# A change to a kernel

A Trainium2 kernel in raw Bass. Each change is traced through the code before it is run; then its result is given, and at the end why.

## The inputs

From the reference program:

~~~python
D_MODEL = 1024
BATCH = 1
SEQ = 1024
DEPTH = 2
PE_DIM = 256
HEAD_DIM = 64
ROPE_THETA = 10000.0
ATT_WIDTH = 3 * D_MODEL // 8
ATT_HEADS = ATT_WIDTH // HEAD_DIM
Q_RANK = D_MODEL // 4
IDX_HEADS = 8
IDX_DIM = 64
TOPK_MAX = 256
Q_BLOCK = 128
RWKV_WIDTH = 3 * D_MODEL // 8
RWKV_HEADS = RWKV_WIDTH // HEAD_DIM
DECAY_RANK = 64
ICLR_RANK = 64
GATE_RANK = 128
GN_EPS = 64e-5
POOL_WINDOWS = (2, 4, 8, 16)
POOL_WIDTH = D_MODEL - ATT_WIDTH - RWKV_WIDTH
POOL_GROUP = POOL_WIDTH // len(POOL_WINDOWS)
A_SIZES = (Q_RANK, HEAD_DIM, HEAD_DIM, IDX_DIM, IDX_HEADS)
B_SIZES = (RWKV_WIDTH, RWKV_WIDTH, RWKV_WIDTH, DECAY_RANK, ICLR_RANK, GATE_RANK)
A_COLS = sum(A_SIZES)
B_COLS = sum(B_SIZES)
N_IN = A_COLS + B_COLS + POOL_WIDTH
MIX_WIDTH = ATT_WIDTH + RWKV_WIDTH + POOL_WIDTH
D_FF = 4 * D_MODEL
ALPHA = (2 * DEPTH) ** 0.25
BETA = (8 * DEPTH) ** -0.25
LN_EPS = 1e-5
RMS_EPS = 1e-6
kernel_name = 'hymba_dsa_rwkv7_pool_deepnorm'
~~~

The reference program's inputs, by name, type and shape:

~~~text
x: float32 [1, 1024, 1024]
p: float32 [2, 1, 1024, 256]
positions: int32 [1, 1024]
ln_emb_g: float32 [1024]
ln_emb_b: float32 [1024]
w_in: float32 [2, 1024, 2120]
w_uq: float32 [2, 256, 384]
w_uqi: float32 [2, 256, 512]
attn_norm_g: float32 [2, 384]
rwkv_mu: float32 [2, 1408]
rwkv_w0: float32 [2, 384]
rwkv_w2: float32 [2, 64, 384]
rwkv_a0: float32 [2, 384]
rwkv_a2: float32 [2, 64, 384]
rwkv_g2: float32 [2, 128, 384]
rwkv_k_k: float32 [2, 384]
rwkv_k_a: float32 [2, 384]
rwkv_r_k: float32 [2, 6, 64]
rwkv_lnx_g: float32 [2, 384]
rwkv_lnx_b: float32 [2, 384]
pool_w: float32 [2, 4, 64, 64]
pool_scale: float32 [2, 256]
w_out: float32 [2, 1024, 1024]
ln1_g: float32 [2, 1024]
ln1_b: float32 [2, 1024]
mlp_w1: float32 [2, 1024, 4096]
mlp_w2: float32 [2, 4096, 1024]
pe_proj: float32 [2, 256, 1024]
pe_gate: float32 [2, 1024, 1024]
pe_gate_b: float32 [2, 1024]
ln2_g: float32 [2, 1024]
ln2_b: float32 [2, 1024]
~~~

## The kernel

This version passes the check below. Parts that the changes do not touch are left out, as marked.

~~~python
from contextlib import ExitStack
import numpy as np
import concourse.bass as bass
from concourse import mybir
F32 = mybir.dt.float32
I32 = mybir.dt.int32
ALU = mybir.AluOpType
ACT = mybir.ActivationFunctionType
ds = bass.ds
P = 128
DM = 1024
S = 1024
DEPTH = 2
KT = DM // P
HALF = 512
NB = S // P
HD = 64
NH = 6
NP = NH // 2
IH = 8
TOPK = 256
FIRST_TOPK = TOPK // P
CH = 64
LEVELS = 5
DFF = 4096
FB = 4
ALPHA = (2 * DEPTH) ** 0.25
LN_EPS = 1e-5
RMS_EPS = 1e-6
GN_EPS = 64e-5
DECAY = float(np.exp(-0.5))
BIG = -1e30
TWO_PI = 2 * np.pi
# ... lines 34 to 36 left out
MAGIC = 1.5 * 2 ** 23
PI_SAFE = 3.1415925
ZW = 18
KIK, KIKSW, CQ0, CQ1, VAIW, PZ0, PZ1, WA, GL = range(9)
R0, K0, V0 = 9, 12, 15
BR, BK, BV, BW, BG = 0, 3, 6, 9, 10
B_OF = {WA: BW, GL: BG, **{R0 + i: BR + i for i in range(3)}, **{K0 + i: BK + i for i in range(3)},
        **{V0 + i: BV + i for i in range(3)}}
PCOL = {}
# ... lines 46 to 50 left out
NPAR = _n
CC = {}
# ... lines 53 to 58 left out
NC2 = 4 * P + 2 * P + LEVELS * P + CH
RING = 4
GAP = 2
N_WOUT, N_GATE, N_MLP = KT, KT + GAP, FB * 2 * KT
W_LAYER = ZW + N_WOUT + N_GATE + N_MLP
MLP0 = ZW + N_WOUT + N_GATE
GAP_SLOTS = [(MLP0 - 1 - i) % RING for i in range(GAP)]
assert W_LAYER % RING == 0 and MLP0 % RING == 0
def mix_plan():
    z = iter(range(5, ZW))
    plan = [("z", i) for i in range(4)] + [("iq", FIRST_TOPK), ("q", 0), ("z", 4), ("vt", 0)]
    left = ZW - 5
    for b in range(FIRST_TOPK, NB):
        plan += [("lg", b), ("att", b - 2)]
        if b + 1 < NB:
            plan.append(("iq", b + 1))
        plan.append(("q", b - 1))
        n = -(-left // (NB - b))
        left -= n
        plan += [("z", next(z)) for _ in range(n)]
        plan.append(("topk", b))
    plan += [("att", NB - 2), ("q", NB - 1), ("att", NB - 1), ("rms", 0)]
    return plan
ATT_ORDER = [("s", 0), ("s", 1), ("pt", 0), ("pt", 1), ("pv", 0), ("s", 2), ("pv", 1), ("s", 3),
# ... lines 83 to 93 left out
    def before(self, turn, use):
        return turn * self.n + (self.at[use] + 1)
    def written(self, turn, use):
        return turn * self.n_full + (self.at_full[use] + 1)
    def read(self, turn, use):
        return turn * self.n + (self.at[use] + 2)
def trunk(nc, xT, pT, pos, w_in, w_uq, w_lr, w_pool, w_out, w_gate, w_pe, w_1, w_2, par, emb, con1, con2, out):
    cs_dram = nc.dram_tensor("cs_scratch", (2, P, S), F32, kind="Internal").ap()
    with ExitStack() as ctx:
        def sb(name, shape, scope=ctx, dt=F32):
            return scope.enter_context(nc.sbuf_tensor(name, shape, dt))
        def sem(name):
            return ctx.enter_context(nc.semaphore(name))
        X = sb("X", [P, KT, S])
        C1 = sb("C1", [P, NC1])
        PAR = sb("PAR", [P, NPAR])
        EMB = sb("EMB", [P, 2 * KT])
        WR = sb("WR", [P, RING, KT, P])
        def cc(name, w=P):
            return C1[:, CC[name]:CC[name] + w]
        def par_col(name, i):
            return PAR[:, PCOL[name] + i:PCOL[name] + i + 1]
        ident, block_ones, mean_ones, causal = cc("ident"), cc("block"), cc("mean"), cc("causal")
        ff = ExitStack()
        H = sb("H", [P, KT, S], ff)
        Hpad = sb("Hpad", [P, KT, S], ff)
        ff.close()
        A3 = sb("A3", [P, 3, S])
        BZ = sb("BZ", [P, 11, S])
        PZ = sb("PZ", [P, 2, S])
        KA2 = A3[:, 2, :]
        m = ExitStack()
        CT = sb("CT", [P, S], m)
        ST = sb("ST", [P, S], m)
        IK2 = sb("IK2", [P, S], m)
        VT = sb("VT", [P, NB, 72], m)
        IW = sb("IW", [P, NB, IH], m)
        UQ = sb("UQ", [P, 14, 2, P], m)
        SC = sb("SC", [P, 2, S], m)
        WK = sb("WK", [P, 2, S], m)
        R = sb("R", [P, 2, S], m)
        PB = sb("PB", [P, 2, S], m)
        PT = sb("PT", [P, 2, NB, P], m)
        QT = sb("QT", [P, 3, P], m)
        IQ = sb("IQ", [P, 4, P], m)
        T2 = sb("T2", [P, 4, P], m)
        OT = sb("OT", [P, NB, NH, HD], m)
        NM = sb("NM", [P, NB, NH], m)
        MX = sb("MX", [P, NB, NH], m)
        SM = sb("SM", [P, NB, NH], m)
        SI = sb("SI", [P, NB, NH], m)
        M8 = sb("M8", [P, 8], m)
        SS = sb("SS", [P, NB], m)
        SD = sb("SD", [P, NB], m)
        SHT = sb("SHT", [P, HALF], m)
        m.close()
        m = ExitStack()
        KK = sb("KK", [P, 3, S], m)
        KA = sb("KA", [P, 3, S], m)
        LP = sb("LP", [P, 3, S], m)
        LG = sb("LG", [P, 3, P], m)
# ... lines 155 to 157 left out
        LWA = sb("LWA", [P, 2, 3, P], pre)
        PW = sb("PW", [P, 2, P], pre)
        T1 = sb("T1", [P, S], pre)
        T3 = sb("T3", [P, S], pre)
        RSM = sb("RSM", [P, S], pre)
        PA = sb("PA", [P, S], pre)
        PC = sb("PC", [P, S], pre)
# ... lines 165 to 167 left out
        PX = sb("PX", [P, 3, 2, CH + 1], loop)
        PI = sb("PI", [P, 3, P], loop)
        AR = sb("AR", [P, 3, 2, P], loop)
        BT = sb("BT", [P, 3, P], loop)
        KTL = sb("KTL", [P, 3, P], loop)
        BH = sb("BH", [P, 3, P], loop)
        KH = sb("KH", [P, 3, P], loop)
        RHS = sb("RHS", [P, NH, P], loop)
        VTOK = sb("VTOK", [P, NH, HD], loop)
        BTOK = sb("BTOK", [P, NH, HD], loop)
        KTOK = sb("KTOK", [P, NH, HD], loop)
        AM = sb("AM", [P, NH, 4, P], loop)
        BM = sb("BM", [P, 2, NH, P], loop)
        TI = sb("TI", [P, NH, P], loop)
        TT = sb("TT", [P, NH, P], loop)
        XS = sb("XS", [P, NH, P], loop)
        WU = XS
        VS = BZ[:, BW, 0:3 * P].rearrange("p (a b) -> p a b", a=3)
        NS = BZ[:, BW, 3 * P:6 * P].rearrange("p (c a b) -> p c a b", c=2, a=3)
        GT = AM[:, 0:3, 2, :]
        MT = AM[:, 3:6, 2, :]
# ... lines 189 to 195 left out
        m.close()
        m = ExitStack()
        Y = sb("Y", [P, KT, S], m)
        PE_IN = sb("PE_IN", [P, 2, S], m)
        SQ = sb("SQ", [P, 2, HALF], m)
        STD = sb("STD", [P, 2, HALF], m)
        RST = sb("RST", [P, 2, HALF], m)
        RB = sb("RB", [P, 4, HALF], m)
        PEW = sb("PEW", [P, KT, 2, P], m)
        m.close()
        banks = [ctx.enter_context(nc.psum_tensor(f"bank{i}", [P, HALF], F32)) for i in range(4)]
        wide1 = ctx.enter_context(nc.psum_tensor("wide1", [P, 2 * HALF], F32))
        wide2 = ctx.enter_context(nc.psum_tensor("wide2", [P, 2 * HALF], F32))
        BK_ = [banks[0][:, :], banks[1][:, :], banks[2][:, :], banks[3][:, :], wide1[:, 0:HALF], wide1[:, HALF:],
               wide2[:, 0:HALF], wide2[:, HALF:]]
        WIDE = [wide1, wide2]
        NARROW = [BK_[2], BK_[3]]
        w_landed = [sem(f"w_landed{i}") for i in range(RING)]
        w_used = sem("w_used")
        par_landed, layer_landed, dup_landed, rwkv_landed, pe_landed = (
            sem(n) for n in ("par_landed", "layer_landed", "dup_landed", "rwkv_landed", "pe_landed"))
# ... lines 217 to 220 left out
        MEETS = 4
        def met_value(L, n):
            return L * (4 * MEETS) + 4 * (n + 2)
        cos_ready, cs_ready = sem("cos_ready"), sem("cs_ready")
        ln_mu, ln_xc, ln_sq, ln_sqf, ln_var, ln_std, ln_xn, ln_out = (
            sem(n) for n in ("ln_mu", "ln_xc", "ln_sq", "ln_sqf", "ln_var", "ln_std", "ln_xn", "ln_out"))
# ... lines 227 to 249 left out
        NTOP = NB - FIRST_TOPK
# ... lines 251 to 275 left out
        N_TILDE = 6
        post_uses = [[(w, i) for i in range(3) for w in ("mean", "bonus")],
                     [(w, i) for i in range(3) for w in ("var", "gate")]]
        pb = [Bank(sem(f"post_full{i}"), sem(f"post_free{i}"), post_uses[i // 2]) for i in range(4)]
        y_sq, y_rstd, bonus_in = (sem(n) for n in ("y_sq", "y_rstd", "bonus_in"))
        D_USES = (N_WOUT + KT + N_MLP) // 2
        d_full = [sem("d_full0"), None, sem("d_full2"), None]
        d_free = [sem(f"d_free{i}") for i in range(4)]
        pe_full = [sem(f"pe_full{i}") for i in range(4)]
        pe_free = [sem(f"pe_free{i}") for i in range(4)]
        gate_ready, relu_h = sem("gate_ready"), sem("relu_h")
        block = ctx.enter_context(nc.Block())
        def hs(hf):
            return slice(hf * HALF, (hf + 1) * HALF)
        def meet(e, L, n):
            e.drain().then_inc(met, 1)
            e.wait_ge(met, met_value(L, n))
            settle(e)
        def settle(e):
            e.sem_inc(passed, 1)
        def landed_per_layer(slot):
            return 16 * (W_LAYER // RING - (slot in GAP_SLOTS))
        def landed_before(i):
            return 16 * (i // RING + 1 - (i >= MLP0 and i % RING in GAP_SLOTS))
        def spread(ap, n):
            return ap.unsqueeze(1).broadcast_to([ap.shape[0], n, ap.shape[1]])
        @block.sync
        def _(e):
            e.dma_start(C1[:, :], con1).then_inc(con_landed, 16)
            e.dma_start(EMB[:, :], emb).then_inc(con_landed, 16)
            e.dma_start(BZ[:, 0, :].bitcast(I32), pos.broadcast_to([P, S])).then_inc(pos_landed, 16)
            e.dma_start(Y[:, :, :], xT).then_inc(x_landed, 16)
            e.wait_ge(cos_ready, 1)
            e.dma_start(cs_dram[0], BZ[:, 4, :]).then_inc(cs_stored, 16)
            e.dma_start(cs_dram[1], BZ[:, 5, :]).then_inc(cs_stored, 16)
            e.wait_ge(cs_stored, 32)
            def weight_block(L, i):
                e.wait_ge(w_used, L * W_LAYER + (i + 1))
                if i < ZW:
                    src = w_in[ds(L, 1), i]
                elif i < ZW + N_WOUT:
                    src = w_out[ds(L, 1), i - ZW]
                else:
                    src = w_gate[ds(L, 1), i - ZW - N_WOUT]
                e.dma_start(WR[:, i % RING, :, :], src[0]).then_inc(w_landed[i % RING], 16)
            with e.Fori(0, DEPTH) as L:
                for i in range(RING):
                    weight_block(L, i)
                e.wait_ge(met, met_value(L, -1))
                e.dma_start(PAR[:, :], par[ds(L, 1)][0]).then_inc(par_landed, 16)
                e.dma_start(CT[:, :], cs_dram[0]).then_inc(layer_landed, 16)
                e.dma_start(ST[:, :], cs_dram[1]).then_inc(layer_landed, 16)
                e.dma_start(UQ[:, :, :, :], w_uq[ds(L, 1)][0]).then_inc(layer_landed, 16)
                weight_block(L, 4)
                weight_block(L, 5)
                e.wait_ge(kik_done, L + 1)
                e.dma_start(A3[HD:P, 2, :], A3[0:HD, 2, :]).then_inc(dup_landed, 16)
                e.dma_start(IK2[0:HD, :], IK2[HD:P, :]).then_inc(dup_landed, 16)
                for i in range(6, ZW + RING):
                    weight_block(L, i)
                e.wait_ge(met, met_value(L, 0))
                e.dma_start(C2[:, :], con2).then_inc(rwkv_landed, 16)
                e.dma_start(LG[:, :, :], w_lr[ds(L, 1)][0, :, 2]).then_inc(rwkv_landed, 16)
                e.dma_start(LWA[:, :, :, :], w_lr[ds(L, 1)][0, :, 0:2]).then_inc(rwkv_landed, 16)
                e.dma_start(PW[:, :, :], w_pool[ds(L, 1)][0]).then_inc(rwkv_landed, 16)
                e.wait_ge(met, met_value(L, 2))
                e.dma_start(PE_IN[:, :, :], pT[ds(L, 1)][0]).then_inc(pe_landed, 16)
                e.dma_start(PEW[:, :, :, :], w_pe[ds(L, 1)][0]).then_inc(pe_landed, 16)
                for i in range(ZW + RING, MLP0 - GAP):
                    weight_block(L, i)
                with e.Fori(0, FB) as f:
                    for i in range(2 * KT):
                        e.wait_ge(w_used, L * W_LAYER + f * (2 * KT) + (MLP0 + i + 1))
                        src = w_1 if i < KT else w_2
                        e.dma_start(WR[:, i % RING, :, :], src[ds(L * FB + f, 1), i % KT][0])\
                         .then_inc(w_landed[i % RING], 16)
            e.wait_ge(ln_out, 16 * (1 + 2 * DEPTH))
            e.dma_start(out, X[:, :, :]).then_inc(out_stored, 16)
            e.wait_ge(out_stored, 16)
        @block.tensor
        def _(e):
            def layer_norm(u):
                for hf in range(2):
                    for kt in range(KT):
                        mm = e.matmul(BK_[4 + hf], mean_ones, Y[:, kt, hs(hf)], start=kt == 0, stop=kt == KT - 1)
                    mm.then_inc(ln_mu, 1)
                for hf in range(2):
                    for kt in range(KT):
                        n = hf * KT + kt
                        e.wait_ge(ln_sq, u * 16 + (n + 1))
                        e.matmul(BK_[6 + hf], mean_ones, SQ[:, n % 2, :], start=kt == 0, stop=kt == KT - 1)\
                         .then_inc(ln_sqf, 1)
# ... lines 368 to 377 left out
            def ring_wait(L, i):
                e.wait_ge(w_landed[i % RING], L * landed_per_layer(i % RING) + landed_before(i))
# ... lines 380 to 433 left out
                def free(bank, use):
                    e.wait_ge(rb[bank].free, rb[bank].before(T, use))
# ... lines 436 to 567 left out
            with e.Fori(0, DEPTH) as L:
# ... lines 569 to 641 left out
                        e.wait_ge(b.free, b.before(L, ("gate", i)))
                        e.matmul(BK_[2 + hf], LG[:, i, :], BZ[:, BG, hs(hf)], start=True, stop=True).then_inc(b.full, 1)
                meet(e, L, 2)
                mixed = [A3[:, i, :] for i in range(3)] + [BZ[:, BR + i, :] for i in range(3)] + \
                        [PZ[:, i, :] for i in range(2)]
                def dense(i, n, src, f=0):
                    e.wait_ge(w_landed[i % RING], L * landed_per_layer(i % RING) + f * (16 * 2 * KT // RING)
                              + landed_before(i))
                    for hf in range(2):
                        b = 2 * (n % 2) + hf
                        e.wait_ge(d_free[b], L * D_USES + f * KT + (n // 2 + 1))
                        for kt in range(KT):
                            if i == MLP0 + KT:
                                e.wait_ge(d_free[2 * (kt % 2) + hf],
                                          L * D_USES + f * KT + ((N_WOUT + KT + kt) // 2 + 2))
                            mm = e.matmul(BK_[b], WR[:, i % RING, kt, :], src(kt)[:, hs(hf)],
                                          start=kt == 0, stop=kt == KT - 1)
                        mm.then_inc((d_full[b], w_used)[hf], 1 + GAP * (hf == 1 and i == MLP0 - GAP - 1))
                for mt in range(KT):
                    dense(ZW + mt, mt, lambda kt: mixed[kt])
                for b in range(4):
                    e.wait_ge(d_free[b], L * D_USES + (N_WOUT // 2 + 1))
                layer_norm(L * 2 + 1)
                e.wait_ge(pe_landed, L * 32 + 32)
                e.wait_ge(ln_out, L * 32 + 32)
                for mt in range(KT):
                    for hf in range(2):
                        b = 2 * (mt % 2) + hf
                        e.wait_ge(pe_free[b], L * 4 + (mt // 2 + 1))
                        for kt in range(2):
                            mm = e.matmul(BK_[4 + b], PEW[:, mt, kt, :], PE_IN[:, kt, hs(hf)],
                                          start=kt == 0, stop=kt == 1)
                        mm.then_inc(pe_full[b], 1)
                    dense(ZW + N_WOUT + mt, N_WOUT + mt, lambda kt: X[:, kt, :])
                with e.Fori(0, FB) as f:
                    for i in range(2 * KT):
                        dense(MLP0 + i, N_WOUT + KT + i, lambda kt: (X if i < KT else H)[:, kt, :], f)
                for b in range(4):
                    e.wait_ge(d_free[b], L * D_USES + (D_USES + 1))
                layer_norm(L * 2 + 2)
                meet(e, L, 3)
        @block.scalar
        def _(e):
            def layer_norm(u, gain, offset):
                for n in range(2 * KT):
                    hf, kt = n // KT, n % KT
                    e.wait_ge(ln_xc, u * 16 + (n + 1))
                    if n >= 2:
                        e.wait_ge(ln_sqf, u * 16 + (n - 1))
                    e.activation(SQ[:, n % 2, :], Y[:, kt, hs(hf)], ACT.Square).then_inc(ln_sq, 1)
                for hf in range(2):
                    e.wait_ge(ln_sqf, u * 16 + KT * (hf + 1))
                    e.activation(STD[:, hf, :], BK_[6 + hf], ACT.Sqrt, bias=LN_EPS).then_inc(ln_std, 1)
                for n in range(2 * KT):
                    hf, kt = n // KT, n % KT
                    e.wait_ge(ln_xn, u * 16 + (n + 1))
                    e.activation(X[:, kt, hs(hf)], Y[:, kt, hs(hf)], ACT.Identity, bias=offset(kt), scale=gain(kt))\
                     .then_inc(ln_out, 1)
            e.wait_ge(cs_ready, 1)
            e.activation(BZ[:, 4, :], BZ[:, 7, :], ACT.Sin)
            e.activation(BZ[:, 5, :], BZ[:, 6, :], ACT.Sin, scale=cc("sgn", 1)).then_inc(cos_ready, 1)
            layer_norm(0, lambda kt: EMB[:, kt:kt + 1], lambda kt: EMB[:, KT + kt:KT + kt + 1])
            meet(e, 0, -1)
            def attention(L, b):
                n = (b + 1) * P
                for what, h in ATT_ORDER:
                    w, seq = h % 2, b * NH + h
                    if what == "s":
                        e.wait_ge(max_ready, L * (NB * NH) + (seq + 1))
                        e.activation(PB[:, w, 0:n], PB[:, w, 0:n], ACT.Exp, bias=NM[:, b, h:h + 1],
                                     scale=HD ** -0.5, accum_out=SM[:, b, h:h + 1]).then_inc(probs_ready, 1)
                    elif what == "pt":
                        e.wait_ge(wide[w].full, wide[w].written(L, (what, b, h)))
                        if seq >= 2:
                            e.wait_ge(pv_done, L * (NB * NH) + (seq - 1))
                        e.activation(PT[:, w, 0:b + 1, :], WIDE[w][:, 0:n].rearrange("p (k q) -> p k q", q=P),
                                     ACT.Copy).then_inc(wide[w].free, 1)
            def exps(t):
                sl = slice(t * P, (t + 1) * P) if isinstance(t, int) else ds(t * P, P)
                for p in range(NP):
                    e.activation(PX[:, p, :, 1:CH + 1], LP[:, p, sl].rearrange("p (c t) -> p c t", c=2), ACT.Exp,
                                 scale=-DECAY).then_inc(exps_ready, 1)
                e.activation(PI[:, :, :], LP[:, :, sl], ACT.Exp, scale=DECAY).then_inc(exps_ready, 1)
                e.activation(VS, BZ[:, BV:BV + 3, sl], ACT.Copy).then_inc(v_staged, 1)
            def rwkv_tile(T, t, more):
                sl = slice(t * P, (t + 1) * P) if isinstance(t, int) else ds(t * P, P)
                def copy(bank, use, dst, src):
                    e.wait_ge(rb[bank].full, rb[bank].written(T, use))
                    e.activation(dst, src, ACT.Copy).then_inc(rb[bank].free, 1)
                def heads(bank, w):
                    return BK_[bank][:, 0:3 * P].rearrange("p (h c) -> p h c", c=w)
# ... lines 733 to 753 left out
            with e.Fori(0, DEPTH) as L:
# ... lines 755 to 830 left out
                        e.activation(G2[:, hs(hf)], BK_[2 + hf], ACT.Sqrt, bias=GN_EPS, scale=1.0 / HD)\
                         .then_inc(b.free, 1)
                meet(e, L, 2)
                layer_norm(L * 2 + 1, lambda kt: par_col("l1g", kt), lambda kt: par_col("l1b", kt))
                for mt in range(KT):
                    for hf in range(2):
                        b = 2 * (mt % 2) + hf
                        if hf == 0:
                            e.wait_ge(d_full[b], L * D_USES + ((N_WOUT + mt) // 2 + 1))
                        else:
                            e.wait_ge(w_used, L * W_LAYER + (RING + ZW + N_WOUT + mt + 1))
                        e.activation(RB[:, b, :], BK_[b], ACT.Sigmoid, bias=par_col("gb", mt)).then_inc(gate_ready, 1)
                with e.Fori(0, FB) as f:
                    for i in range(KT):
                        for hf in range(2):
                            b = 2 * (i % 2) + hf
                            if hf == 0:
                                e.wait_ge(d_full[b], L * D_USES + f * KT + ((N_WOUT + KT + i) // 2 + 1))
                            else:
                                e.wait_ge(w_used, L * W_LAYER + f * (2 * KT) + (RING + MLP0 + i + 1))
                            e.activation(RB[:, b, :], BK_[b], ACT.Relu).then_inc(relu_h, 1)
                layer_norm(L * 2 + 2, lambda kt: par_col("l2g", kt), lambda kt: par_col("l2b", kt))
                meet(e, L, 3)
        @block.gpsimd
        def _(e):
            meet(e, 0, -1)
            def shift(tile, mu):
# ... lines 858 to 869 left out
                e.drain()
            def tilde(T, t, last=None):
                sl = slice(t * P, (t + 1) * P) if isinstance(t, int) else ds(t * P, P)
                def chunks(ap):
                    return ap.rearrange("p a (c t) -> p a c t", c=2)
# ... lines 875 to 897 left out
            def level_masks(T):
                e.wait_ge(rb[1].free, rb[1].read(T, "h5"))
                for i in range(1, LEVELS + 1):
                    if i > 2:
                        e.wait_ge(rb[1].full, rb[1].written(T, f"XO{i - 2}"))
                    mask = C2[:, 6 * P + (i - 1) * P:6 * P + i * P]
                    e.tensor_tensor(BM[:, i % 2, :, :], AM[:, :, 0, :], spread(mask, NH), ALU.mult).then_inc(masked, 1)
            with e.Fori(0, DEPTH) as L:
# ... lines 906 to 922 left out
                meet(e, L, 0)
                for j in range(2):
                    z, src, dst = PZ[:, j, :], PZ[:, j, :], PA
                    if j:
                        pass
                    for step in (1, 2) if j == 0 else (1, 2, 4, 8):
                        e.tensor_copy(dst[:, 0:step], src[:, 0:step])
                        e.tensor_tensor(dst[:, step:S], src[:, step:S], src[:, 0:S - step], ALU.add)
# ... lines 931 to 946 left out
                    tilde(L * NB + t + 1, t + 1, L * NB + t)
                level_masks(L * NB + (NB - 1))
                meet(e, L, 2)
                meet(e, L, 3)
        @block.vector
        def _(e):
            def layer_norm(u):
                for hf in range(2):
                    e.wait_ge(ln_mu, u * 2 + (hf + 1))
                    for kt in range(KT):
                        e.tensor_tensor(Y[:, kt, hs(hf)], Y[:, kt, hs(hf)], BK_[4 + hf], ALU.subtract)\
                         .then_inc(ln_xc, 1)
                for hf in range(2):
                    e.wait_ge(ln_std, u * 2 + (hf + 1))
                    e.reciprocal(RST[:, hf, :], STD[:, hf, :])
                    e.drain()
                    for kt in range(KT):
                        e.tensor_tensor(Y[:, kt, hs(hf)], Y[:, kt, hs(hf)], RST[:, hf, :], ALU.mult)\
                         .then_inc(ln_xn, 1)
            e.wait_ge(con_landed, 32)
            e.wait_ge(pos_landed, 16)
# ... lines 968 to 1060 left out
                def full(bank, use):
                    e.wait_ge(rb[bank].full, rb[bank].written(T, use))
# ... lines 1063 to 1105 left out
            with e.Fori(0, DEPTH) as L:
# ... lines 1107 to 1209 left out
                        e.tensor_tensor(BZ[:, BR + i, hs(hf)], BK_[2 + hf], LP[:, i, hs(hf)], ALU.mult)\
                         .then_inc(pb[2 + hf].free, 1)
                meet(e, L, 2)
                for mt in range(KT):
                    for hf in range(2):
                        b = 2 * (mt % 2) + hf
                        if hf == 0:
                            e.wait_ge(d_full[b], L * D_USES + (mt // 2 + 1))
                        else:
                            e.wait_ge(w_used, L * W_LAYER + (RING + ZW + mt + 1))
                        e.scalar_tensor_tensor(Y[:, mt, hs(hf)], X[:, mt, hs(hf)], ALPHA, BK_[b], ALU.mult, ALU.add)\
                         .then_inc(d_free[b], 1)
                layer_norm(L * 2 + 1)
                e.wait_ge(ln_out, L * 32 + 32)
                for mt in range(KT):
                    for hf in range(2):
                        b = 2 * (mt % 2) + hf
                        e.wait_ge(pe_full[b], L * 4 + (mt // 2 + 1))
                        e.wait_ge(gate_ready, L * 16 + (2 * mt + hf + 1))
                        e.tensor_tensor(RST[:, hf, :], RB[:, b, :], BK_[4 + b], ALU.mult).then_inc(pe_free[b], 1)
                        e.drain()
                        e.scalar_tensor_tensor(Y[:, mt, hs(hf)], X[:, mt, hs(hf)], ALPHA, RST[:, hf, :],
                                               ALU.mult, ALU.add).then_inc(d_free[b], 1)
                with e.Fori(0, FB) as f:
                    for i in range(KT):
                        for hf in range(2):
                            b = 2 * (i % 2) + hf
                            e.wait_ge(relu_h, L * (16 * FB) + f * 16 + (2 * i + hf + 1))
                            e.tensor_tensor(H[:, i, hs(hf)], RB[:, b, :], RB[:, b, :], ALU.mult).then_inc(d_free[b], 1)
                    for i in range(KT):
                        for hf in range(2):
                            b = 2 * (i % 2) + hf
                            if hf == 0:
                                e.wait_ge(d_full[b], L * D_USES + f * KT + ((N_WOUT + 2 * KT + i) // 2 + 1))
                            else:
                                e.wait_ge(w_used, L * W_LAYER + f * (2 * KT) + (RING + MLP0 + KT + i + 1))
                            e.tensor_tensor(Y[:, i, hs(hf)], Y[:, i, hs(hf)], BK_[b], ALU.add).then_inc(d_free[b], 1)
                layer_norm(L * 2 + 2)
                meet(e, L, 3)
def constants():
    i = np.arange(P)
    f = np.float32
    c1 = np.zeros((P, NC1), f)
    c1[:, CC["ident"]:CC["ident"] + P] = np.eye(P)
    c1[:, CC["block"]:CC["block"] + P] = i[:, None] // HD == i[None] // HD
    c1[:, CC["mean"]:CC["mean"] + P] = 1.0 / DM
    c1[:, CC["causal"]:CC["causal"] + P] = np.where(i[None] <= i[:, None], 0.0, BIG)
    c1[:, CC["invf"]] = f(10000.0) ** (-np.arange(0, HD, 2, dtype=f) / f(HD))[i % 32]
    c1[:, CC["sgn"]] = np.where(i % HD < HD // 2, -1.0, 1.0)
    for j in range(2):
        win = np.where(i < HD, (2, 8)[j], (4, 16)[j])
        c1[:, CC["invc"] + 16 * j:CC["invc"] + 16 * (j + 1)] = 1.0 / np.minimum(np.arange(16)[None] + 1, win[:, None])
        c1[:, CC["invw"] + j] = 1.0 / win
    same = i[:, None] // CH == i[None] // CH
    before, upto = same & (i[:, None] < i[None]), same & (i[:, None] <= i[None])
    c2 = np.zeros((P, NC2), f)
    c2[:, 0:4 * P] = np.concatenate([before, upto, before, upto], 1)
    def merge(s):
        return (i[:, None] // (2 * s) == i[None] // (2 * s)) & (i[:, None] // s % 2 == 1) & (i[None] // s % 2 == 0)
    c2[:, 4 * P:5 * P], c2[:, 5 * P:6 * P] = merge(1), merge(1).T
    for n in range(1, LEVELS + 1):
        c2[:, (5 + n) * P:(6 + n) * P] = merge(2 ** n).T
    c2[:, NC2 - CH:] = i[:, None] % CH == np.arange(CH)[None]
    return c1, c2
def kernel(**inputs):
# ... lines 1275 to 1279 left out
    def blocks(w, kt, cols):
        L, _, M = w.shape
        return w.reshape(L, kt, P, M // cols, cols).transpose(0, 3, 2, 1, 4)
# ... lines 1283 to 1305 left out
    emb = _np.concatenate([a["ln_emb_g"], a["ln_emb_b"]]).reshape(2 * KT, P).T
    con1, con2 = constants()
    w1 = blocks(a["mlp_w1"], KT, P)
    w1 = w1.reshape(DEPTH * FB, KT, P, KT, P)
    w2 = a["mlp_w2"].reshape(DEPTH * FB, KT * P, DM)
    arrays = {
        "xT": a["x"][0].T.reshape(KT, P, S).transpose(1, 0, 2),
        "pT": a["p"][:, 0].transpose(0, 2, 1).reshape(DEPTH, 2, P, S).transpose(0, 2, 1, 3),
# ... lines 1314 to 1317 left out
        "w_out": blocks(a["w_out"], KT, P),
        "w_gate": blocks(a["pe_gate"], KT, P),
        "w_pe": blocks(a["pe_proj"], 2, P).transpose(0, 2, 1, 3, 4),
        "w_1": w1, "w_2": blocks(w2, KT, P),
        "par": par, "emb": emb, "con1": con1, "con2": con2,
    }
    nc = _bacc.Bacc("TRN2", target_bir_lowering=False, num_devices=1)
    ins, args = {}, []
    for name, v in arrays.items():
        v = _np.ascontiguousarray(v)
        ins[f"in_{name}"] = v
        args.append(nc.dram_tensor(f"in_{name}", v.shape, _mybir.dt.from_np(v.dtype), kind="ExternalInput").ap())
    args.append(nc.dram_tensor("out_T", (P, KT, S), F32, kind="ExternalOutput").ap())
# ... lines 1331 to 1335 left out
~~~

## The check

Each version is built for the chip and then run in the instruction-level simulator with its race detector on. The run must end, and the outputs must be finite and agree with the reference within bounds. A version can fail by a data race, a semaphore race, a deadlock, NaN or inf, wrong values, a read of memory that it has not written, or a refusal by the build. The simulator fills memory that was never written with NaN and refuses most reads of bytes that still belong to an earlier tile.

## Change 1, to the kernel above

~~~diff
--- before.py
+++ after.py
@@ -3,6 +3,7 @@
 import concourse.bass as bass
 from concourse import mybir
 F32 = mybir.dt.float32
+F32R = mybir.dt.float32r
 I32 = mybir.dt.int32
 ALU = mybir.AluOpType
 ACT = mybir.ActivationFunctionType
@@ -23,7 +24,8 @@
 CH = 64
 LEVELS = 5
 DFF = 4096
-FB = 4
+FB = 8
+FT = DFF // FB // P
 ALPHA = (2 * DEPTH) ** 0.25
 LN_EPS = 1e-5
 RMS_EPS = 1e-6
@@ -59,11 +61,12 @@
 NC2 = 4 * P + 2 * P + LEVELS * P + CH
 RING = 4
 GAP = 2
-N_WOUT, N_GATE, N_MLP = KT, KT + GAP, FB * 2 * KT
+N_F = 2 * FT
+N_WOUT, N_GATE, N_MLP = KT, KT + GAP, FB * N_F
 W_LAYER = ZW + N_WOUT + N_GATE + N_MLP
 MLP0 = ZW + N_WOUT + N_GATE
 GAP_SLOTS = [(MLP0 - 1 - i) % RING for i in range(GAP)]
-assert W_LAYER % RING == 0 and MLP0 % RING == 0
+assert W_LAYER % RING == 0 and MLP0 % RING == 0 and N_F % RING == 0 and 2 * FT == KT
 def mix_plan():
     z = iter(range(5, ZW))
     plan = [("z", i) for i in range(4)] + [("iq", FIRST_TOPK), ("q", 0), ("z", 4), ("vt", 0)]
@@ -104,7 +107,6 @@
             return scope.enter_context(nc.sbuf_tensor(name, shape, dt))
         def sem(name):
             return ctx.enter_context(nc.semaphore(name))
-        X = sb("X", [P, KT, S])
         C1 = sb("C1", [P, NC1])
         PAR = sb("PAR", [P, NPAR])
         EMB = sb("EMB", [P, 2 * KT])
@@ -115,12 +117,19 @@
             return PAR[:, PCOL[name] + i:PCOL[name] + i + 1]
         ident, block_ones, mean_ones, causal = cc("ident"), cc("block"), cc("mean"), cc("causal")
         ff = ExitStack()
-        H = sb("H", [P, KT, S], ff)
-        Hpad = sb("Hpad", [P, KT, S], ff)
+        XH = sb("XH", [P, KT, S], ff, F32R)
+        XL = sb("XL", [P, KT, S], ff, F32R)
+        HH = sb("HH", [P, FT, S], ff, F32R)
+        HL = sb("HL", [P, FT, S], ff, F32R)
         ff.close()
+        ff = ExitStack()
+        sb("under_mh", [P, KT + KT, S], ff)
+        MH = sb("MH", [P, KT, S], ff, F32R)
+        ff.close()
+        X = sb("X", [P, KT, S])
         A3 = sb("A3", [P, 3, S])
+        PZ = sb("PZ", [P, 2, S])
         BZ = sb("BZ", [P, 11, S])
-        PZ = sb("PZ", [P, 2, S])
         KA2 = A3[:, 2, :]
         m = ExitStack()
         CT = sb("CT", [P, S], m)
@@ -196,12 +205,17 @@
         m.close()
         m = ExitStack()
         Y = sb("Y", [P, KT, S], m)
-        PE_IN = sb("PE_IN", [P, 2, S], m)
+        WH = sb("WH", [P, 2, KT, P], m, F32R)
+        WL = sb("WL", [P, 2, KT, P], m, F32R)
         SQ = sb("SQ", [P, 2, HALF], m)
         STD = sb("STD", [P, 2, HALF], m)
         RST = sb("RST", [P, 2, HALF], m)
+        out_only = ExitStack()
+        ML = sb("ML", [P, KT, S], out_only, F32R)
+        out_only.close()
+        PE_IN = sb("PE_IN", [P, 2, S], m)
+        PEW = sb("PEW", [P, KT, 2, P], m)
         RB = sb("RB", [P, 4, HALF], m)
-        PEW = sb("PEW", [P, KT, 2, P], m)
         m.close()
         banks = [ctx.enter_context(nc.psum_tensor(f"bank{i}", [P, HALF], F32)) for i in range(4)]
         wide1 = ctx.enter_context(nc.psum_tensor("wide1", [P, 2 * HALF], F32))
@@ -278,12 +292,25 @@
                      [(w, i) for i in range(3) for w in ("var", "gate")]]
         pb = [Bank(sem(f"post_full{i}"), sem(f"post_free{i}"), post_uses[i // 2]) for i in range(4)]
         y_sq, y_rstd, bonus_in = (sem(n) for n in ("y_sq", "y_rstd", "bonus_in"))
-        D_USES = (N_WOUT + KT + N_MLP) // 2
-        d_full = [sem("d_full0"), None, sem("d_full2"), None]
+        N_DENSE = FT + KT
+        D_USES = (N_WOUT + KT + FB * N_DENSE) // 2
+        d_full = [sem(f"d_full{i}") for i in range(4)]
         d_free = [sem(f"d_free{i}") for i in range(4)]
         pe_full = [sem(f"pe_full{i}") for i in range(4)]
         pe_free = [sem(f"pe_free{i}") for i in range(4)]
-        gate_ready, relu_h = sem("gate_ready"), sem("relu_h")
+        gate_ready, relu_h, square_ready, high_ready, low_ready, w_high = (
+            sem(n) for n in ("gate_ready", "relu_h", "square_ready", "high_ready", "low_ready", "w_high"))
+        w_low, high_x, low_x = sem("w_low"), sem("high_x"), sem("low_x")
+        m_high, m_low = sem("m_high"), sem("m_low")
+        N_SPLIT = N_WOUT + KT + FB * N_F
+        def split_seq(i):
+            return i - ZW - (GAP if i >= MLP0 else 0)
+        def last_tile(i):
+            if i < MLP0:
+                return i - ZW
+            j = i - MLP0
+            return N_WOUT + KT + (j if j < FT else FT + 2 * (j - FT) + 1)
+        mixed = [A3[:, i, :] for i in range(3)] + [BZ[:, BR + i, :] for i in range(3)] + [PZ[:, i, :] for i in range(2)]
         block = ctx.enter_context(nc.Block())
         def hs(hf):
             return slice(hf * HALF, (hf + 1) * HALF)
@@ -339,15 +366,19 @@
                 e.dma_start(LWA[:, :, :, :], w_lr[ds(L, 1)][0, :, 0:2]).then_inc(rwkv_landed, 16)
                 e.dma_start(PW[:, :, :], w_pool[ds(L, 1)][0]).then_inc(rwkv_landed, 16)
                 e.wait_ge(met, met_value(L, 2))
-                e.dma_start(PE_IN[:, :, :], pT[ds(L, 1)][0]).then_inc(pe_landed, 16)
-                e.dma_start(PEW[:, :, :, :], w_pe[ds(L, 1)][0]).then_inc(pe_landed, 16)
+                settle(e)
                 for i in range(ZW + RING, MLP0 - GAP):
                     weight_block(L, i)
+                    if i == ZW + N_WOUT + 1:
+                        e.wait_ge(d_full[3], L * D_USES + N_WOUT // 2)
+                        settle(e)
+                        e.dma_start(PE_IN[:, :, :], pT[ds(L, 1)][0]).then_inc(pe_landed, 16)
+                        e.dma_start(PEW[:, :, :, :], w_pe[ds(L, 1)][0]).then_inc(pe_landed, 16)
                 with e.Fori(0, FB) as f:
-                    for i in range(2 * KT):
-                        e.wait_ge(w_used, L * W_LAYER + f * (2 * KT) + (MLP0 + i + 1))
-                        src = w_1 if i < KT else w_2
-                        e.dma_start(WR[:, i % RING, :, :], src[ds(L * FB + f, 1), i % KT][0])\
+                    for i in range(N_F):
+                        e.wait_ge(w_used, L * W_LAYER + f * N_F + (MLP0 + i + 1))
+                        src = w_1 if i < FT else w_2
+                        e.dma_start(WR[:, i % RING, :, :], src[ds(L * FB + f, 1), i % FT][0])\
                          .then_inc(w_landed[i % RING], 16)
             e.wait_ge(ln_out, 16 * (1 + 2 * DEPTH))
             e.dma_start(out, X[:, :, :]).then_inc(out_stored, 16)
@@ -642,47 +673,54 @@
                         e.wait_ge(b.free, b.before(L, ("gate", i)))
                         e.matmul(BK_[2 + hf], LG[:, i, :], BZ[:, BG, hs(hf)], start=True, stop=True).then_inc(b.full, 1)
                 meet(e, L, 2)
-                mixed = [A3[:, i, :] for i in range(3)] + [BZ[:, BR + i, :] for i in range(3)] + \
-                        [PZ[:, i, :] for i in range(2)]
-                def dense(i, n, src, f=0):
-                    e.wait_ge(w_landed[i % RING], L * landed_per_layer(i % RING) + f * (16 * 2 * KT // RING)
-                              + landed_before(i))
+                def dense(n, i, ws, high, low, kts=KT, f=0, ready=None):
+                    e.wait_ge(w_low, L * N_SPLIT + f * N_F + (split_seq(i) + 1))
+                    s = split_seq(i) % 2
                     for hf in range(2):
                         b = 2 * (n % 2) + hf
-                        e.wait_ge(d_free[b], L * D_USES + f * KT + (n // 2 + 1))
-                        for kt in range(KT):
-                            if i == MLP0 + KT:
-                                e.wait_ge(d_free[2 * (kt % 2) + hf],
-                                          L * D_USES + f * KT + ((N_WOUT + KT + kt) // 2 + 2))
-                            mm = e.matmul(BK_[b], WR[:, i % RING, kt, :], src(kt)[:, hs(hf)],
-                                          start=kt == 0, stop=kt == KT - 1)
-                        mm.then_inc((d_full[b], w_used)[hf], 1 + GAP * (hf == 1 and i == MLP0 - GAP - 1))
+                        e.wait_ge(d_free[b], L * D_USES + f * (N_DENSE // 2) + (n // 2 + 1))
+                        for kt in range(kts):
+                            if ready:
+                                ready(kt, hf)
+                            w, q = ws(kt), hs(hf)
+                            e.matmul(BK_[b], WH[:, s, w, :], high[:, kt, q], start=kt == 0, stop=False)
+                            e.matmul(BK_[b], WH[:, s, w, :], low[:, kt, q], start=False, stop=False)
+                            mm = e.matmul(BK_[b], WL[:, s, w, :], high[:, kt, q], start=False, stop=kt == kts - 1)
+                        mm.then_inc(d_full[b], 1)
                 for mt in range(KT):
-                    dense(ZW + mt, mt, lambda kt: mixed[kt])
+                    dense(mt, ZW + mt, lambda kt: kt, MH, ML,
+                          ready=(lambda kt, hf: e.wait_ge(m_low, L * KT + (kt + 1)) if hf == 0 else None)
+                          if mt == 0 else None)
                 for b in range(4):
                     e.wait_ge(d_free[b], L * D_USES + (N_WOUT // 2 + 1))
                 layer_norm(L * 2 + 1)
                 e.wait_ge(pe_landed, L * 32 + 32)
-                e.wait_ge(ln_out, L * 32 + 32)
                 for mt in range(KT):
                     for hf in range(2):
                         b = 2 * (mt % 2) + hf
+                        if mt < 2:
+                            e.wait_ge(ln_std, (L * 2 + 2) * 2)
                         e.wait_ge(pe_free[b], L * 4 + (mt // 2 + 1))
                         for kt in range(2):
                             mm = e.matmul(BK_[4 + b], PEW[:, mt, kt, :], PE_IN[:, kt, hs(hf)],
                                           start=kt == 0, stop=kt == 1)
                         mm.then_inc(pe_full[b], 1)
-                    dense(ZW + N_WOUT + mt, N_WOUT + mt, lambda kt: X[:, kt, :])
+                    dense(N_WOUT + mt, ZW + N_WOUT + mt, lambda kt: kt, XH, XL,
+                          ready=(lambda kt, hf: e.wait_ge(low_x, L * 16 + (hf * KT + kt + 1))) if mt == 0 else None)
                 with e.Fori(0, FB) as f:
-                    for i in range(2 * KT):
-                        dense(MLP0 + i, N_WOUT + KT + i, lambda kt: (X if i < KT else H)[:, kt, :], f)
+                    for j in range(FT):
+                        dense(N_WOUT + KT + j, MLP0 + j, lambda kt: kt, XH, XL, f=f)
+                    for n in range(KT):
+                        dense(N_WOUT + KT + FT + n, MLP0 + FT + n // 2, lambda kt: n % 2 * FT + kt, HH, HL, FT, f,
+                              (lambda kt, hf: e.wait_ge(low_ready, L * (2 * FT * FB) + f * (2 * FT) + (2 * kt + hf + 1)))
+                              if n == 0 else None)
                 for b in range(4):
                     e.wait_ge(d_free[b], L * D_USES + (D_USES + 1))
                 layer_norm(L * 2 + 2)
                 meet(e, L, 3)
         @block.scalar
         def _(e):
-            def layer_norm(u, gain, offset):
+            def layer_norm(u, gain, offset, dst, high=None):
                 for n in range(2 * KT):
                     hf, kt = n // KT, n % KT
                     e.wait_ge(ln_xc, u * 16 + (n + 1))
@@ -692,15 +730,20 @@
                 for hf in range(2):
                     e.wait_ge(ln_sqf, u * 16 + KT * (hf + 1))
                     e.activation(STD[:, hf, :], BK_[6 + hf], ACT.Sqrt, bias=LN_EPS).then_inc(ln_std, 1)
-                for n in range(2 * KT):
-                    hf, kt = n // KT, n % KT
-                    e.wait_ge(ln_xn, u * 16 + (n + 1))
-                    e.activation(X[:, kt, hs(hf)], Y[:, kt, hs(hf)], ACT.Identity, bias=offset(kt), scale=gain(kt))\
-                     .then_inc(ln_out, 1)
+                for n in range(2 * KT + (high is not None)):
+                    if n < 2 * KT:
+                        hf, kt = n // KT, n % KT
+                        e.wait_ge(ln_xn, u * 16 + (n + 1))
+                        e.activation(dst[:, kt, hs(hf)], Y[:, kt, hs(hf)], ACT.Identity, bias=offset(kt),
+                                     scale=gain(kt)).then_inc(ln_out, 1)
+                    if high is not None and n > 0:
+                        hf, kt = (n - 1) // KT, (n - 1) % KT
+                        e.wait_ge(ln_out, u * 16 + n)
+                        e.activation(high[:, kt, hs(hf)], dst[:, kt, hs(hf)], ACT.Copy).then_inc(high_x, 1)
             e.wait_ge(cs_ready, 1)
             e.activation(BZ[:, 4, :], BZ[:, 7, :], ACT.Sin)
             e.activation(BZ[:, 5, :], BZ[:, 6, :], ACT.Sin, scale=cc("sgn", 1)).then_inc(cos_ready, 1)
-            layer_norm(0, lambda kt: EMB[:, kt:kt + 1], lambda kt: EMB[:, KT + kt:KT + kt + 1])
+            layer_norm(0, lambda kt: EMB[:, kt:kt + 1], lambda kt: EMB[:, KT + kt:KT + kt + 1], X)
             meet(e, 0, -1)
             def attention(L, b):
                 n = (b + 1) * P
@@ -831,25 +874,49 @@
                         e.activation(G2[:, hs(hf)], BK_[2 + hf], ACT.Sqrt, bias=GN_EPS, scale=1.0 / HD)\
                          .then_inc(b.free, 1)
                 meet(e, L, 2)
-                layer_norm(L * 2 + 1, lambda kt: par_col("l1g", kt), lambda kt: par_col("l1b", kt))
+                def split_high(L, i, f=0):
+                    e.wait_ge(w_landed[i % RING], L * landed_per_layer(i % RING) + f * (16 * N_F // RING)
+                              + landed_before(i))
+                    if i >= MLP0 + 2:
+                        n = last_tile(i - 2)
+                        e.wait_ge(d_full[2 * (n % 2) + 1], L * D_USES + f * (N_DENSE // 2) + (n // 2 + 1))
+                    elif i >= MLP0:
+                        n = N_WOUT + KT - 2 + (i - MLP0)
+                        e.wait_ge(d_full[2 * (n % 2) + 1], L * D_USES + f * (N_DENSE // 2) + (n // 2 + 1))
+                    elif i >= ZW + 2:
+                        n = last_tile(i - 2)
+                        e.wait_ge(d_full[2 * (n % 2) + 1], L * D_USES + (n // 2 + 1))
+                    e.activation(WH[:, split_seq(i) % 2, :, :], WR[:, i % RING, :, :], ACT.Copy).then_inc(w_high, 1)
+                split_high(L, ZW)
+                for kt in range(KT):
+                    e.activation(MH[:, kt, :], mixed[kt], ACT.Copy).then_inc(m_high, 1)
+                for i in range(ZW + 1, ZW + N_WOUT):
+                    split_high(L, i)
+                split_high(L, ZW + N_WOUT)
+                layer_norm(L * 2 + 1, lambda kt: par_col("l1g", kt), lambda kt: par_col("l1b", kt), Y, XH)
                 for mt in range(KT):
+                    if mt + 1 < KT:
+                        split_high(L, ZW + N_WOUT + mt + 1)
                     for hf in range(2):
                         b = 2 * (mt % 2) + hf
-                        if hf == 0:
-                            e.wait_ge(d_full[b], L * D_USES + ((N_WOUT + mt) // 2 + 1))
-                        else:
-                            e.wait_ge(w_used, L * W_LAYER + (RING + ZW + N_WOUT + mt + 1))
+                        e.wait_ge(d_full[b], L * D_USES + ((N_WOUT + mt) // 2 + 1))
                         e.activation(RB[:, b, :], BK_[b], ACT.Sigmoid, bias=par_col("gb", mt)).then_inc(gate_ready, 1)
                 with e.Fori(0, FB) as f:
-                    for i in range(KT):
+                    split_high(L, MLP0, f)
+                    for j in range(FT):
+                        split_high(L, MLP0 + j + 1, f)
+                        n = N_WOUT + KT + j
                         for hf in range(2):
-                            b = 2 * (i % 2) + hf
-                            if hf == 0:
-                                e.wait_ge(d_full[b], L * D_USES + f * KT + ((N_WOUT + KT + i) // 2 + 1))
-                            else:
-                                e.wait_ge(w_used, L * W_LAYER + f * (2 * KT) + (RING + MLP0 + i + 1))
+                            b = 2 * (n % 2) + hf
+                            e.wait_ge(d_full[b], L * D_USES + f * (N_DENSE // 2) + (n // 2 + 1))
                             e.activation(RB[:, b, :], BK_[b], ACT.Relu).then_inc(relu_h, 1)
-                layer_norm(L * 2 + 2, lambda kt: par_col("l2g", kt), lambda kt: par_col("l2b", kt))
+                        for hf in range(2):
+                            b = 2 * (n % 2) + hf
+                            e.wait_ge(square_ready, L * (2 * FT * FB) + f * (2 * FT) + (2 * j + hf + 1))
+                            e.activation(HH[:, j, hs(hf)], RB[:, b, :], ACT.Copy).then_inc(high_ready, 1)
+                    for j in range(FT + 1, N_F):
+                        split_high(L, MLP0 + j, f)
+                layer_norm(L * 2 + 2, lambda kt: par_col("l2g", kt), lambda kt: par_col("l2b", kt), X)
                 meet(e, L, 3)
         @block.gpsimd
         def _(e):
@@ -923,8 +990,6 @@
                 meet(e, L, 0)
                 for j in range(2):
                     z, src, dst = PZ[:, j, :], PZ[:, j, :], PA
-                    if j:
-                        pass
                     for step in (1, 2) if j == 0 else (1, 2, 4, 8):
                         e.tensor_copy(dst[:, 0:step], src[:, 0:step])
                         e.tensor_tensor(dst[:, step:S], src[:, step:S], src[:, 0:S - step], ALU.add)
@@ -947,6 +1012,17 @@
                     tilde(L * NB + t + 1, t + 1, L * NB + t)
                 level_masks(L * NB + (NB - 1))
                 meet(e, L, 2)
+                def split_low(i, f=0):
+                    s = split_seq(i) % 2
+                    e.wait_ge(w_high, L * N_SPLIT + f * N_F + (split_seq(i) + 1))
+                    e.tensor_tensor(WL[:, s, :, :], WR[:, i % RING, :, :], WH[:, s, :, :].bitcast(F32), ALU.subtract)
+                    e.drain().then_inc(w_low, 1)
+                    e.drain().then_inc(w_used, 1 + GAP * (i == MLP0 - GAP - 1))
+                for i in range(ZW, MLP0 - GAP):
+                    split_low(i)
+                with e.Fori(0, FB) as f:
+                    for i in range(N_F):
+                        split_low(MLP0 + i, f)
                 meet(e, L, 3)
         @block.vector
         def _(e):
@@ -1210,17 +1286,22 @@
                         e.tensor_tensor(BZ[:, BR + i, hs(hf)], BK_[2 + hf], LP[:, i, hs(hf)], ALU.mult)\
                          .then_inc(pb[2 + hf].free, 1)
                 meet(e, L, 2)
+                for kt in range(KT):
+                    e.wait_ge(m_high, L * KT + (kt + 1))
+                    e.tensor_tensor(ML[:, kt, :], mixed[kt], MH[:, kt, :].bitcast(F32), ALU.subtract)\
+                     .then_inc(m_low, 1)
                 for mt in range(KT):
                     for hf in range(2):
                         b = 2 * (mt % 2) + hf
-                        if hf == 0:
-                            e.wait_ge(d_full[b], L * D_USES + (mt // 2 + 1))
-                        else:
-                            e.wait_ge(w_used, L * W_LAYER + (RING + ZW + mt + 1))
+                        e.wait_ge(d_full[b], L * D_USES + (mt // 2 + 1))
                         e.scalar_tensor_tensor(Y[:, mt, hs(hf)], X[:, mt, hs(hf)], ALPHA, BK_[b], ALU.mult, ALU.add)\
                          .then_inc(d_free[b], 1)
                 layer_norm(L * 2 + 1)
-                e.wait_ge(ln_out, L * 32 + 32)
+                for n in range(2 * KT):
+                    hf, kt = n // KT, n % KT
+                    e.wait_ge(high_x, L * 16 + (n + 1))
+                    e.tensor_tensor(XL[:, kt, hs(hf)], Y[:, kt, hs(hf)], XH[:, kt, hs(hf)].bitcast(F32),
+                                    ALU.subtract).then_inc(low_x, 1)
                 for mt in range(KT):
                     for hf in range(2):
                         b = 2 * (mt % 2) + hf
@@ -1228,21 +1309,26 @@
                         e.wait_ge(gate_ready, L * 16 + (2 * mt + hf + 1))
                         e.tensor_tensor(RST[:, hf, :], RB[:, b, :], BK_[4 + b], ALU.mult).then_inc(pe_free[b], 1)
                         e.drain()
-                        e.scalar_tensor_tensor(Y[:, mt, hs(hf)], X[:, mt, hs(hf)], ALPHA, RST[:, hf, :],
+                        e.scalar_tensor_tensor(Y[:, mt, hs(hf)], Y[:, mt, hs(hf)], ALPHA, RST[:, hf, :],
                                                ALU.mult, ALU.add).then_inc(d_free[b], 1)
                 with e.Fori(0, FB) as f:
+                    for j in range(FT):
+                        n = N_WOUT + KT + j
+                        for hf in range(2):
+                            b = 2 * (n % 2) + hf
+                            e.wait_ge(relu_h, L * (2 * FT * FB) + f * (2 * FT) + (2 * j + hf + 1))
+                            e.tensor_tensor(RB[:, b, :], RB[:, b, :], RB[:, b, :], ALU.mult).then_inc(square_ready, 1)
+                        for hf in range(2):
+                            b = 2 * (n % 2) + hf
+                            e.wait_ge(high_ready, L * (2 * FT * FB) + f * (2 * FT) + (2 * j + hf + 1))
+                            e.tensor_tensor(HL[:, j, hs(hf)], RB[:, b, :], HH[:, j, hs(hf)].bitcast(F32),
+                                            ALU.subtract).then_inc(low_ready, 1)
+                            e.drain().then_inc(d_free[b], 1)
                     for i in range(KT):
+                        n = N_WOUT + KT + FT + i
                         for hf in range(2):
-                            b = 2 * (i % 2) + hf
-                            e.wait_ge(relu_h, L * (16 * FB) + f * 16 + (2 * i + hf + 1))
-                            e.tensor_tensor(H[:, i, hs(hf)], RB[:, b, :], RB[:, b, :], ALU.mult).then_inc(d_free[b], 1)
-                    for i in range(KT):
-                        for hf in range(2):
-                            b = 2 * (i % 2) + hf
-                            if hf == 0:
-                                e.wait_ge(d_full[b], L * D_USES + f * KT + ((N_WOUT + 2 * KT + i) // 2 + 1))
-                            else:
-                                e.wait_ge(w_used, L * W_LAYER + f * (2 * KT) + (RING + MLP0 + KT + i + 1))
+                            b = 2 * (n % 2) + hf
+                            e.wait_ge(d_full[b], L * D_USES + f * (N_DENSE // 2) + (n // 2 + 1))
                             e.tensor_tensor(Y[:, i, hs(hf)], Y[:, i, hs(hf)], BK_[b], ALU.add).then_inc(d_free[b], 1)
                 layer_norm(L * 2 + 2)
                 meet(e, L, 3)
@@ -1306,8 +1392,9 @@
     emb = _np.concatenate([a["ln_emb_g"], a["ln_emb_b"]]).reshape(2 * KT, P).T
     con1, con2 = constants()
     w1 = blocks(a["mlp_w1"], KT, P)
-    w1 = w1.reshape(DEPTH * FB, KT, P, KT, P)
-    w2 = a["mlp_w2"].reshape(DEPTH * FB, KT * P, DM)
+    w1 = w1.reshape(DEPTH * FB, FT, P, KT, P)
+    w2 = blocks(a["mlp_w2"].reshape(DEPTH * FB, FT * P, DM), FT, P)
+    w2 = w2.reshape(DEPTH * FB, FT, 2, P, FT, P).transpose(0, 1, 3, 2, 4, 5).reshape(DEPTH * FB, FT, P, KT, P)
     arrays = {
         "xT": a["x"][0].T.reshape(KT, P, S).transpose(1, 0, 2),
         "pT": a["p"][:, 0].transpose(0, 2, 1).reshape(DEPTH, 2, P, S).transpose(0, 2, 1, 3),
@@ -1318,7 +1405,7 @@
         "w_out": blocks(a["w_out"], KT, P),
         "w_gate": blocks(a["pe_gate"], KT, P),
         "w_pe": blocks(a["pe_proj"], 2, P).transpose(0, 2, 1, 3, 4),
-        "w_1": w1, "w_2": blocks(w2, KT, P),
+        "w_1": w1, "w_2": w2,
         "par": par, "emb": emb, "con1": con1, "con2": con2,
     }
     nc = _bacc.Bacc("TRN2", target_bir_lowering=False, num_devices=1)
~~~

### Trace

1. The diff in order.
- F32R is added. FB 4→8, FT=4, N_F=8, N_MLP=64, with stronger asserts.
- X moves below the overlay. XH, XL, HH, HL and MH are added, and PZ goes before BZ.
- WH, WL and ML are added. ML shares bytes with PE_IN, PEW and RB.
- Semaphores: d_full on all four banks, plus square_ready, high_ready, low_ready, w_high, w_low, high_x, low_x, m_high, m_low. Helpers `split_seq`, `last_tile`, `mixed`.
- Sync: two settles, PE_IN/PEW loaded later, MLP loads by N_F.
- Tensor: `dense` issues three F32R products per kt; new `ready` waits; `ln_std` wait before banks 4–7.
- Scalar: LN gains dst/high; `split_high`; MH and HH copies.
- Gpsimd: dead `if j: pass` goes; `split_low` now drives w_used.
- Vector: ML, XL, square and HL. Host: w_1/w_2 repacked.

2. Layout from base B, after WR. XH 0–32K, XL 32–64K, HH 64–80K, HL 80–96K. MH is 64–96K. X 0–32K, A3 32–44K, PZ 44–52K, BZ 52–96K. So MH covers BZ[3..10], while `mixed` uses A3, PZ and BZ[0..2]. Does the MH copy destroy its source? No: BZ[0..2] ends at 64K.

3. Space. Y 32K, WH 8K, WL 8K, SQ/STD/RST 12K, ML 32K: 92K. With 96K and WR 16K that is 204K = 208896 bytes. C1 has at least 4*128+1+1+32+2 = 548 columns, 2192 bytes; EMB is 64. That gives 211152 plus PAR. The Trainium skill gives about 208 KiB usable, leaving about 1,700 bytes, or about 420 columns for PAR. NPAR is left out; the printed names take 40 columns. PE_IN+PEW+RB is 24K, under ML's 32K. No overflow shows.

4. Who reads XH's bytes as X? Vector's `X*ALPHA + BK_` runs before its `layer_norm`, and Scalar writes XH only after `ln_xn`. Gate and MLP residuals now use Y, written by that LN. The final LN writes X after ln_mu, which PE issues after the last XH matmul; matmuls complete in program order. XL covers `mixed`, whose readers finish before low_x work: Vector's ML is earlier and its completion is carried by m_low, d_full; Scalar's MH copies precede high_x. Closed.

5. Ring counts. W_LAYER=18+8+10+64=100, MLP0=36. Block 36 waits 37, seed 4, so 33 uses: block 32 in slot 0 is read. Gpsimd's block 33 adds 3, giving 36 without seed; block 38 needs 35 and block 40 needs 37, which is block 36's use. Per f each slot lands twice, 32, equal to `16 * N_F // RING`. Scalar's WR read is covered since Gpsimd waits w_high before its own read and the drained w_used. Across layers, meet 3 separates Gpsimd's increments from later ones.

6. WH/WL slots. N_SPLIT=80. Block 20 waits tile 0 (d_full[1]≥1). Block 26 waits tile 6 (≥4). MLP: block 38 waits tile 16, block 42 waits `last_tile(40)`=21 in bank 3, block 43 waits 23. For f=1, block 36 waits n=14: bank 1 at 6+8=14. The previous occupant is block 42, whose last tile is 25 in bank 3. Is bank 1 the wrong bank? Count 14 on bank 1 is tile 26 of f=0, later than 25 on an engine that completes in order; stricter, and safe. Block 37 at n=15 gives bank 3 count 14, tile 27, its exact occupant. WL follows through w_high.

7. Could that stricter wait hang? Tile 26 needs w_low for block 43, which Scalar split in the previous trip, and d_free of tile 24, given by Vector without Scalar. No cycle. In the j loop: block 37 needs tile 15, block 38 tile 16 (already relu'd), block 40 tile 18. Block 42 needs tile 21, after all HH copies are issued. Each is reachable.

8. Output projection start. Scalar: split 18, eight MH copies, split 19, then split 20 waiting tile 0. Tile 0 needs w_low 1 and m_low 8, from MH copies already issued. Sync loads 27, then waits d_full[3]≥4, tile 7; blocks through 25 are loaded and need nothing from 28 on. PE_IN/PEW then overwrite ML, all of whose readers precede tile 7's last matmul. RB is first written after a gate tile is full. Closed.

9. Bank counts. D_USES=(8+8+96)/2=56. Per bank: 4 + 4 + 8*(2+4)=56 d_free and d_full increments. Tiles 16..27 per f, offset 6. The end wait is 57 with the seed. First trip tile 16 waits 9, last f=7 tile 27 waits 42+14=56: tile 25 freed. Matches.

10. Gate phase. Banks 4–7 against LN reads: `ln_std` ≥ (2L+2)*2 is both STD activations of u=2L+1, themselves behind all ln_xc. Closed for mt<2; later mt use pe_free. `ready` waits low_x at hf*8+kt+1, matching Vector's order. Scalar's Copy of Y into XH waits its own ln_out count n. Vector alters Y after gate_ready and its own XL pass.

11. Activation chain. Relu→RB, relu_h; square in place, square_ready; HH copy, high_ready; HL subtract, low_ready, drain, d_free. RB[b] is rewritten only after tile n+2, which waited that d_free. HH of f+1 is written after tile 16 of f+1 is full, hence after tile 27 of f. low_ready: 8 per f, 64 per layer; kt-major 2*kt+hf+1 agrees. Tile 20 alone waits, and its hf=0/hf=1 passes cover everything.

12. Weights. w2 becomes (16,8,P,4,P), regrouped by column pairs to (16,4,P,2*4,P); index `n%2*FT+kt` picks column block n. w1 regroups 32 column blocks as 8 by 4. Sums agree; high*high + high*low + low*high drops only low*low.

13. Operands. F32R is written by ScalarE, VectorE and GpSimd in SBUF only, with no PSUM on GpSimd; both matmul operands are F32R, N=512 in one bank. DVE inputs start at partition 0. The Trainium skill names float32r matmuls but does not say how a write to it rounds. `passed` is only incremented in printed lines; its waits, if any, are left out.

14. Weighing. No printed count, overlay or order breaks. The riskiest access is the late PE_IN/PEW load over ML, closed by `e.wait_ge(d_full[3], L * D_USES + N_WOUT // 2)`. Remaining doubt lies in F32R acceptance by the builder and the small space margin. The forecast is a pass.

Verdict before the run: it passes the check (chance of passing: 79 in 100).

### Result

The version passed the check.

## Why change 1 passed

A near version failed with a data race:

~~~text
RaceCondition: Single-core race (core 0)
READ(Y) without proper synchronization with prior op WRITE(Y) which is Activation instruction #550, but this READ is only synchronized with Activation instructions through #549.
Prior Instruction I-6254 : ACT Activation wait:S[ln_xn]>=R[Activation_tmp_6171] out=[dt.float32@Y_set:[[8192, 128], [1, 512]]] in=[dt.float32@Y_set:[[8192, 128], [1, 512]], dt.float32@PAR_set+45:[[77, 128], [1, 1]], dt.float32@PAR_set+37:[[77, 128], [1, 1]], 0] func=ActivationFunctionType.Identity  update:S[ln_out]++1
[cut]
~~~

From that version to this one (the hunks that bear on the fault; one other is left out):

~~~diff
--- before.py
+++ after.py
@@ -719,5 +721,5 @@
         @block.scalar
         def _(e):
-            def layer_norm(u, gain, offset, dst):
+            def layer_norm(u, gain, offset, dst, high=None):
                 for n in range(2 * KT):
                     hf, kt = n // KT, n % KT
@@ -729,9 +731,14 @@
                     e.wait_ge(ln_sqf, u * 16 + KT * (hf + 1))
                     e.activation(STD[:, hf, :], BK_[6 + hf], ACT.Sqrt, bias=LN_EPS).then_inc(ln_std, 1)
-                for n in range(2 * KT):
-                    hf, kt = n // KT, n % KT
-                    e.wait_ge(ln_xn, u * 16 + (n + 1))
-                    e.activation(dst[:, kt, hs(hf)], Y[:, kt, hs(hf)], ACT.Identity, bias=offset(kt), scale=gain(kt))\
-                     .then_inc(ln_out, 1)
+                for n in range(2 * KT + (high is not None)):
+                    if n < 2 * KT:
+                        hf, kt = n // KT, n % KT
+                        e.wait_ge(ln_xn, u * 16 + (n + 1))
+                        e.activation(dst[:, kt, hs(hf)], Y[:, kt, hs(hf)], ACT.Identity, bias=offset(kt),
+                                     scale=gain(kt)).then_inc(ln_out, 1)
+                    if high is not None and n > 0:
+                        hf, kt = (n - 1) // KT, (n - 1) % KT
+                        e.wait_ge(ln_out, u * 16 + n)
+                        e.activation(high[:, kt, hs(hf)], dst[:, kt, hs(hf)], ACT.Copy).then_inc(high_x, 1)
             e.wait_ge(cs_ready, 1)
             e.activation(BZ[:, 4, :], BZ[:, 7, :], ACT.Sin)
@@ -887,8 +894,5 @@
                     split_high(L, i)
                 split_high(L, ZW + N_WOUT)
-                layer_norm(L * 2 + 1, lambda kt: par_col("l1g", kt), lambda kt: par_col("l1b", kt), Y)
-                for n in range(2 * KT):
-                    hf, kt = n // KT, n % KT
-                    e.activation(XH[:, kt, hs(hf)], Y[:, kt, hs(hf)], ACT.Copy).then_inc(high_x, 1)
+                layer_norm(L * 2 + 1, lambda kt: par_col("l1g", kt), lambda kt: par_col("l1b", kt), Y, XH)
                 for mt in range(KT):
                     if mt + 1 < KT:
~~~

The near version broke between ScalarE's `layer_norm`, where one activation writes `Y`, and a later activation on the same engine that copies it to `XH`. The near version issued all sixteen Identity writes into `Y`, then sixteen Copies with no wait. Its message names the unordered write: Activation #550, output at the start of `Y`, bias and scale from `PAR`, updating `ln_out`. That is the Identity for kt 0, half 0. The reader is cut off; it is likely the first Copy into `XH`.

The passing version puts `e.wait_ge(ln_out, u * 16 + n)` before each Copy. At L=0, u=1, so the first Copy waits for 17: sixteen increments from the embedding norm plus this Identity. The last waits for 32, the sixteenth. The loop runs 17 trips and issues the next Identity before each wait but the last, which has none left to issue, so every wait names a write already issued and cannot hang.

The deciding rule comes from the message read together with the repair: issue order on one engine, TensorE's matmuls apart, does not order a read after a write. The Trainium skill (VectorE DRAIN section) agrees in part, with stale reads measured between adjacent instructions, including a ScalarE accumulator output used as `scale`. A whole tile read back sixteen activations later on the chip: not run. The old norm wrote `X` from `Y` and ScalarE did not read `X` back there, so it needed no such wait.

The trace in hindsight. The forecast was right. Step 10 decided the point the near version broke: "Scalar's Copy of Y into XH waits its own ln_out count n", which recounts to 17 for the first Copy and 32 for the last at L=0. It states the wait without the same-engine hazard behind it, and step 14 ranks the late load over `ML` as riskier. Step 3 rested on left-out `NPAR` and `NC1`; the message's 77-column `PAR` is 308 bytes, leaving about 1,400 of the about 1,700 if C1 has 548 columns. Steps 13 and 14 left open F32R acceptance and the waits on `passed`; the build and the simulator pass settle these for the checker, not for the chip.

To carry over. When a change makes ScalarE read back a tile that ScalarE itself has just written, check that a wait with a count that covers that write, or an explicit drain, stands before the read.
